# A change to a kernel

A Trainium2 kernel in Tile for eight cores. Each change is traced through the code before it is run; then its result is given, and at the end why.

## The inputs

From the reference program:

~~~python
D_MODEL = 1024
BATCH = 1
SEQ = 512
DEPTH = 1
CHUNK = 64
Q_BLOCK = 128
N_META = 16
SB_HEADS = 8
SB_HEAD_DIM = 64
GLA_HEADS = 4
GLA_HEAD_DK = 128
GLA_HEAD_DV = 256
GATE_RANK = 16
GATE_TAU = 16.0
D_FF = 2816
CONV_W = 3
N_BRANCHES = 2
EPS = 1e-6
SB_WIDTH = SB_HEADS * SB_HEAD_DIM
GLA_K_WIDTH = GLA_HEADS * GLA_HEAD_DK
GLA_V_WIDTH = GLA_HEADS * GLA_HEAD_DV
IN_WIDTHS = (SB_WIDTH, SB_WIDTH, SB_WIDTH, GLA_K_WIDTH, GLA_K_WIDTH, GLA_V_WIDTH, GLA_V_WIDTH, GATE_RANK, N_BRANCHES * D_MODEL)
IN_TOTAL = 3 * SB_WIDTH + 2 * GLA_K_WIDTH + 2 * GLA_V_WIDTH + GATE_RANK + N_BRANCHES * D_MODEL
kernel_name = "hybrid_stickbreak_gla_convffn_block"
_drawn_inputs = setup_float32
def setup_float32(seed: int = 0) -> dict:
    key = jax.random.key(0)
    ks = jax.random.split(key, 20)
    f32 = jnp.float32
    def nrm(k, shape, scale):
        return jax.random.normal(k, shape, f32) * scale
    def gain(k, n):
        return 1.0 + 0.02 * jax.random.normal(k, (DEPTH, n), f32)
    return {
        "x": nrm(ks[0], (BATCH, SEQ, D_MODEL), 1.0),
        "meta_tokens": nrm(ks[1], (N_META, D_MODEL), 1.0),
        "norm_mix_pre": gain(ks[2], D_MODEL),
        "w_in": nrm(ks[3], (DEPTH, D_MODEL, IN_TOTAL), D_MODEL ** -0.5),
        "w_gk_up": nrm(ks[4], (DEPTH, GATE_RANK, GLA_K_WIDTH), GATE_RANK ** -0.5),
        "b_gk": nrm(ks[5], (DEPTH, GLA_K_WIDTH), 0.1),
        "gla_head_norm": gain(ks[6], GLA_HEAD_DV),
        "w_sb_out": nrm(ks[7], (DEPTH, SB_WIDTH, D_MODEL), SB_WIDTH ** -0.5),
        "w_gla_out": nrm(ks[8], (DEPTH, GLA_V_WIDTH, D_MODEL), GLA_V_WIDTH ** -0.5),
        "w_o": nrm(ks[9], (DEPTH, D_MODEL, D_MODEL), D_MODEL ** -0.5),
        "norm_mix_post": gain(ks[10], D_MODEL),
        "norm_ffn_pre": gain(ks[11], D_MODEL),
        "w_ffn_up": nrm(ks[12], (DEPTH, D_MODEL, D_FF), D_MODEL ** -0.5),
        "w_ffn_gate": nrm(ks[13], (DEPTH, D_MODEL, D_FF), D_MODEL ** -0.5),
        "conv_w": nrm(ks[14], (DEPTH, CONV_W, D_FF), CONV_W ** -0.5),
        "conv_b": nrm(ks[15], (DEPTH, D_FF), 0.02),
        "w_ffn_down": nrm(ks[16], (DEPTH, D_FF, D_MODEL), D_FF ** -0.5),
        "norm_ffn_post": gain(ks[17], D_MODEL),
    }
def setup_float32(seed=0):
    import zlib
    import numpy as np
    out = dict(_drawn_inputs(seed))
    spreads = {}
    factors = {'gla_head_norm': 4.892,
     'norm_mix_post': 3.547,
     'norm_ffn_pre': 3.407,
     'conv_b': 4.79,
     'norm_ffn_post': 4.973}
    for name, (base, spread) in spreads.items():
        noise = np.random.default_rng([zlib.crc32(name.encode()), seed]).standard_normal(out[name].shape)
        drawn = base * np.exp(spread * noise) if base else spread * noise
        out[name] = __import__('jax').numpy.asarray(drawn.astype(out[name].dtype))
    for name, factor in factors.items():
        out[name] = (out[name] * factor).astype(out[name].dtype)
    return out
def setup_inputs():
    return {k: jnp.asarray(v).astype(jnp.bfloat16) for k, v in setup_float32(0).items()}
~~~

## The kernel

This version passes the check below. Lines that stand in the diff are not repeated here, as marked.

~~~python
from concourse import mybir, bass
from concourse.masks import make_identity
F = mybir.ActivationFunctionType
A = mybir.AluOpType
G = [list(range(8))]
ALL = ("core_a", "core_b", "hbm")
def input_shard_spec():
    return {
        "w_gk_up": (None, None, ("core_a", "core_b")),
        "b_gk": (None, ("core_a", "core_b")),
        "gla_head_norm": (None, "hbm"),
        "w_ffn_up": (None, None, ALL),
        "w_ffn_gate": (None, None, ALL),
        "conv_w": (None, None, ALL),
        "conv_b": (None, ALL),
    }
def kernel(tc, ins, outs):
    nc = tc.nc
    bf = mybir.dt.bfloat16
    f32 = mybir.dt.float32
    V, S, P, T = nc.vector, nc.scalar, nc.gpsimd, nc.tensor
    out = outs[0]
# ... lines 23 to 39 stand in the diff
        V.memset(negtri[:], -1.0)
        P.affine_select(out=negtri[:], in_=negtri[:], pattern=[[-1, 128]], compare_op=A.is_ge, fill=0.0, base=0, channel_multiplier=1)
        smask = sb([128, 128], bf, "smask")
        V.memset(smask[:], 0.0)
        P.affine_select(out=smask[:], in_=smask[:], pattern=[[1, 128]], compare_op=A.is_ge, fill=-1e30, base=-1, channel_multiplier=-1)
        cmask = sb([128, 128], bf, "cmask")
        V.memset(cmask[:], 1.0)
        P.affine_select(out=cmask[:], in_=cmask[:], pattern=[[1, 128]], compare_op=A.is_ge, fill=0.0, base=0, channel_multiplier=-1)
        V.memset(cmask[0:64, 64:128], 0.0)
        pairm = sb([128, 2, 64], f32, "pairm")
        V.tensor_copy(pairm[0:64, 0, :], ident[0:64, 0:64])
        V.tensor_copy(pairm[0:64, 1, :], ident[0:64, 0:64])
        V.tensor_copy(pairm[64:128, 0, :], ident[64:128, 64:128])
        V.tensor_copy(pairm[64:128, 1, :], ident[64:128, 64:128])
        epsc = sb([128, 1], f32, "epsc")
# ... lines 55 to 62 stand in the diff
            xt.append(t)
            if j == 0:
                nc.sync.dma_start(out=t[16:128, :], in_=x[0, 0:112, :])
                S.dma_start(out=t[0:16, :], in_=ins["meta_tokens"][:, :])
# ... lines 67 to 86 stand in the diff
        for nm, off, n in groups:
            wcol[nm] = (c0, n)
            c0 += n
        wsl = {}
        for nm, off, n in groups:
            if nm in ("k", "gv"):
                continue
# ... lines 94 to 111 stand in the diff
        for w, nm in ((wsb, "w_sb_out"), (wgl, "w_gla_out"), (wo, "w_o")):
            for i in range(2 if nm == "w_sb_out" else 4):
                nc.sync.dma_start(out=w[:, 2 * i:2 * i + 2, :], in_=ins[nm][0, 256 * i:256 * i + 256, :].rearrange("(k p) c -> p k c", p=128))
        wup = sb([128, 8, 352], bf, "wup")
        wga = sb([128, 8, 352], bf, "wga")
        for w, nm in ((wup, "w_ffn_up"), (wga, "w_ffn_gate")):
            for i in range(2):
                nc.sync.dma_start(out=w[:, 4 * i:4 * i + 4, :], in_=ins[nm][0, 512 * i:512 * i + 512, :].rearrange("(k p) c -> p k c", p=128))
        MT = [(0, 128), (128, 128), (256, 96)]
        crow = sb([12, 128], bf, "crow")
        V.memset(crow[:], 0.0)
        for m, (m0, mn) in enumerate(MT):
            nc.sync.dma_start(out=crow[4 * m:4 * m + 3, 0:mn], in_=ins["conv_w"][0, :, m0:m0 + mn])
            nc.sync.dma_start(out=crow[4 * m + 3:4 * m + 4, 0:mn], in_=ins["conv_b"][0:1, m0:m0 + mn])
# ... lines 126 to 132 stand in the diff
            if m < 2:
                t = sb([128, 8, 1024], bf, f"wd{m}")
                wd.append([t[:, r, :] for r in range(8)])
                for i in range(4):
                    nc.sync.dma_start(out=t[0:mn, 2 * i:2 * i + 2, :], in_=src[m0:m0 + mn, 2 * i:2 * i + 2, :])
            else:
                ts = [sb([128, 1024], bf, f"wd2_{r}", ["x0", "x1", "x2", "x3", "x4", "w_gq", "w_gk", "w_gr"][r]) for r in range(8)]
# ... lines 140 to 146 stand in the diff
            ssq = pool.tile([128, 1], f32, name="ssq", tag="ssq", bufs=5)
            S.activation(junk[0:n, :], xt[j][0:n, :], F.Square, accum_out=ssq[0:n, :])
            lg = pool.tile([128, 1], f32, name="lg", tag="lg", bufs=5)
            S.activation(lg[0:n, :], ssq[0:n, :], F.Ln, scale=1.0 / 1024, bias=epsc[0:n, :])
            rs = pool.tile([128, 1], f32, name="rs", tag="rs", bufs=5)
            S.activation(rs[0:n, :], lg[0:n, :], F.Exp, scale=-0.5)
            dg = pool.tile([128, 128], bf, name="dg", tag="dg", bufs=5)
            V.tensor_scalar(dg[0:n, 0:n], ident[0:n, 0:n], rs[0:n, :], None, A.mult)
            for hf in range(2):
                pt = ps("p", 5)
                for k in range(4):
                    T.matmul(pt[:, 128 * k:128 * k + n], lhsT=xt[j][0:n, 128 * (4 * hf + k):128 * (4 * hf + k) + 128], rhs=dg[0:n, 0:n], start=True, stop=True)
# ... lines 159 to 164 stand in the diff
                pt = ps("p", 5)
                for k in range(8):
# ... lines 167 to 180 stand in the diff
            T.matmul(pt[:, 0:tn], lhsT=gku[:], rhs=glr[:, t0:t0 + tn], start=True, stop=True)
            S.activation(sp[:, t0:t0 + tn], pt[:, 0:tn], F.Softplus, scale=-1.0, bias=nbgk[:])
        zb = [ps("z", 3) for _ in range(3)]
        ZP = [(0, 0, 512, 0, 0), (1, 128, 400, 1, 0), (0, 512, 16, 1, 400), (2, 256, 272, 2, 0), (3, 384, 144, 2, 272), (4, 512, 16, 2, 416)]
# ... lines 185 to 192 stand in the diff
                    continue
                kk = kn(j)
                diag = q0 == 128 * j
                T.matmul(zb[b][0:kk, o:o + n], lhsT=kT[:, 128 * j:128 * j + kk], rhs=qT[:, q0:q0 + n], start=(o == 0), stop=False, skip_group_check=True)
                if diag:
                    T.matmul(zb[b][0:kk, o:o + kk], lhsT=ident[0:kk, 0:kk], rhs=smask[0:kk, 0:kk], start=False, stop=False, skip_group_check=True)
            if b < 2:
                S.activation(spz[:, b, 0:BW[b]], zb[b][:, 0:BW[b]], F.Softplus)
# ... lines 201 to 215 stand in the diff
        V.tensor_copy(mid[:, 0:8], C[:, 0:512].rearrange("p (c t) -> p c t", c=8)[:, :, 31])
        V.tensor_copy(mid[:, 8:9], C[:, 519:520])
        D = sb([128, 528], f32, "D")
        V.tensor_tensor(D[:, 0:512].rearrange("p (c t) -> p c t", c=8), C[:, 0:512].rearrange("p (c t) -> p c t", c=8), mid[:, 0:8].unsqueeze(2).broadcast_to([128, 8, 64]), A.subtract)
        V.tensor_scalar(D[:, 512:528], C[:, 512:528], mid[:, 8:9], None, A.subtract)
        V.tensor_scalar(D[:], D[:], 640.0, -640.0, A.min, A.max)
        eq = sb([128, 528], f32, "eq")
        ek = sb([128, 528], f32, "ek")
        S.activation(eq[:], D[:], F.Exp, scale=-1.0 / 16)
        S.activation(ek[:], D[:], F.Exp, scale=1.0 / 16)
        dm = sb([128, 8], f32, "dm")
# ... lines 227 to 232 stand in the diff
                    continue
                kk = kn(j)
                T.matmul(zb[b][0:kk, o:o + n], lhsT=negtri[0:kk, 0:kk], rhs=spz[0:kk, b, o:o + n], start=False, stop=False, skip_group_check=True)
                for (j2, q2, n2, b2, o2) in ZP:
                    if j2 <= j:
                        continue
                    lo, hi = max(q0, q2), min(q0 + n, q2 + n2)
                    if lo >= hi:
                        continue
                    k2 = kn(j2)
                    T.matmul(zb[b][0:kk, o + lo - q0:o + hi - q0], lhsT=negone[0:k2, 0:kk], rhs=spz[0:k2, b2, o2 + lo - q2:o2 + hi - q2], start=False, stop=False, skip_group_check=True)
            if b < 2:
                S.activation(wz[:, b, 0:BW[b]], zb[b][:, 0:BW[b]], F.Exp)
# ... lines 246 to 255 stand in the diff
        ptk = ps("p", 5, [128, 512], bf)
        for j in range(4):
            T.transpose(ptk[:, 128 * j:128 * j + 128], kt[:, 128 * j:128 * j + 128], ident[:])
        V.tensor_copy(ktok[:].rearrange("p a b -> p (a b)"), ptk[:])
        pa = ps("p", 5)
        pa4 = ps("p", 5)
        for j in range(5):
            n = kn(j)
            T.matmul((pa[0:n, 128 * j:128 * j + n] if j < 4 else pa4[0:n, 0:n]), lhsT=kt[:, 128 * j:128 * j + n], rhs=qt[:, 128 * j:128 * j + n], start=True, stop=True, skip_group_check=True)
        att = sb([128, 5, 128], bf, "att")
        V.tensor_tensor(att[:, 0:4, :], pa[:].rearrange("p (a b) -> p a b", a=4), cmask[:].unsqueeze(1).broadcast_to([128, 4, 128]), A.mult)
        V.tensor_tensor(att[0:16, 4, 0:16], pa4[0:16, 0:16], cmask[0:16, 0:16], A.mult)
        U = sb([128, 8, 128], f32, "U")
        Tb = sb([128, 8, 128], bf, "Tb")
        pb = [ps("p", 5) for _ in range(2)]
        for c in range(8):
            b0 = 64 * (c % 2)
            T.matmul(pb[c % 2][:, 128 * (c // 2):128 * (c // 2) + 128], lhsT=ktok[b0:b0 + 64, c // 2, :], rhs=vt[b0:b0 + 64, c // 2, 64:192], start=True, stop=True, skip_group_check=True)
        for c in range(8):
            bc = pb[c % 2][:, 128 * (c // 2):128 * (c // 2) + 128]
            if c == 0:
                V.tensor_copy(U[:, 0, :], bc)
# ... lines 278 to 283 stand in the diff
            for (j, q0, n, b, o) in ZP:
                lo, hi = max(q0, t0), min(q0 + n, t0 + tn)
                if lo >= hi:
                    continue
                kk = kn(j)
                for cg in range(2):
                    T.matmul(po[hi_][64 * cg:64 * cg + 64, lo - t0:hi - t0], lhsT=vt[0:kk, j, 0:64], rhs=wz[0:kk, b, o + lo - q0:o + hi - q0], start=(lo == t0 and j == 0), stop=False, skip_group_check=True)
# ... lines 291 to 308 stand in the diff
        poo = [ps("p", 5) for _ in HALF]
        def pieces(c):
            a, b = 64 * c, 64 * c + (64 if c < 8 else 16)
            r = []
            for hi_, (t0, tn) in enumerate(HALF):
                lo, hi = max(a, t0), min(b, t0 + tn)
                if lo < hi:
                    r.append((hi_, lo, hi))
            return r
        for hf in range(2):
            for j in range(5):
                n = kn(j)
                t0, tn = HALF[hf]
                lo, hi = max(128 * j, t0), min(128 * j + n, t0 + tn)
                if lo < hi:
                    T.matmul(poo[hf][:, lo - t0:hi - t0], lhsT=vt[0:n, j, 64:192], rhs=att[0:n, j, lo - 128 * j:hi - 128 * j], start=(lo == t0), stop=False, skip_group_check=True)
            for c in range(1, 9):
                for hi_, lo, hi in pieces(c):
                    if hi_ != hf:
                        continue
                    t0 = HALF[hf][0]
                    T.matmul(poo[hf][:, lo - t0:hi - t0], lhsT=Tb[:, c - 1, :], rhs=qt[:, lo:hi], start=False, stop=False, skip_group_check=True)
# ... lines 331 to 362 stand in the diff
        V.tensor_copy(sbx[64:128], s2[64:128, 1])
        hss = sb([128, 4, 66], f32, "hss")
        o2 = orx[:, :, 66:132].rearrange("p (h b) t -> p b h t", b=2)
        V.tensor_tensor(hss[:], o2[:, 0], o2[:, 1], A.add)
        lnh = sb([128, 264], f32, "lnh")
        rsh = sb([128, 4, 66], f32, "rsh")
        S.activation(lnh[:], hss[:].rearrange("p a b -> p (a b)"), F.Ln, scale=1.0 / 256, bias=epsc[:])
        S.activation(rsh[:].rearrange("p a b -> p (a b)"), lnh[:], F.Exp, scale=-0.5)
        on = sb([128, 8, 66], bf, "on", "kt")
        V.tensor_tensor(on[:].rearrange("p (h b) t -> p h b t", b=2), orx[:, :, 0:66].rearrange("p (h b) t -> p h b t", b=2), rsh[:].unsqueeze(2).broadcast_to([128, 4, 2, 66]), A.mult)
        mp = sb([128, 8, 66], bf, "mp", "osq")
        psb = [ps("z", 3) for _ in range(2)]
        pgl = [ps("p", 5) for _ in range(2)]
        for hf in range(2):
            for m in range(4):
# ... lines 378 to 417 stand in the diff
            V.tensor_tensor(mg[:, sl, :], mg[:, sl, :], r1[:].unsqueeze(1).broadcast_to([128, 4, 66]), A.mult)
            V.tensor_tensor(h1[:, sl, :], mg[:, sl, :], xoT[:, sl, :], A.add)
            S.activation(hsq[:, sl, :], h1[:, sl, :], F.Square)
        r2 = chan_rstd(hsq, epsc, "b")
        for hf in range(2):
            sl = slice(4 * hf, 4 * hf + 4)
            V.tensor_tensor(hg[:, sl, :], h1[:, sl, :], g_fpre[:, sl].unsqueeze(2).broadcast_to([128, 4, 66]), A.mult)
        hs = [sb([128, 4, 64], bf, f"hs{i}") for i in range(2)]
        hh = sb([128, 8, 2], bf, "hh")
        for hf in range(2):
            sl = slice(4 * hf, 4 * hf + 4)
# ... lines 429 to 444 stand in the diff
        T.transpose(pcw[:, 0:12], crow[:], ident[0:12, 0:12])
        V.tensor_copy(cw[:].rearrange("p a b -> p (a b)"), pcw[:, 0:12])
        phal = ps("z", 3)
# ... lines 448 to 476 stand in the diff
            for r in range(8):
                for hf in range(2):
                    T.matmul(pd[64 * hf:64 * hf + 64, :], lhsT=arx[m][0:mn, r, :], rhs=wd[m][r][0:mn, 512 * hf:512 * hf + 512], start=(m == 0 and r == 0), stop=(m == 2 and r == 7), skip_group_check=True)
        jk = sb([128, 512], bf, "jk")
        fss = sb([128, 1], f32, "fss")
        S.activation(jk[:], pd[:], F.Square, accum_out=fss[:])
        fg = sb([128, 512], f32, "fg")
        V.tensor_tensor(fg[:], pd[:], gfp[:], A.mult)
        ppr = ps("z", 3)
        T.matmul(ppr[:, 0:1], lhsT=pairm[:].rearrange("p a b -> p (a b)"), rhs=fss[:], start=True, stop=True)
        fl = sb([128, 1], f32, "fl")
# ... lines 488 to 499 stand in the diff
~~~

## The check

Each version is built for the chip and then run in the instruction-level simulator with its race detector on. The run must end, and the outputs must be finite and agree with the reference within bounds. A version can fail by a data race, a semaphore race, a deadlock, NaN or inf, wrong values, a read of memory that it has not written, or a refusal by the build. The simulator fills memory that was never written with NaN and refuses most reads of bytes that still belong to an earlier tile. Tile gives a tile its slot at its first write; tiles of one tag take their slots in the order in which the code first writes them, while other ready work may be reordered; a deadlock over slots is found when the kernel is built.

## Change 1, to the kernel above

~~~diff
--- before.py
+++ after.py
@@ -23,17 +23,26 @@
     x = ins["x"]
     HALF = [(0, 272), (272, 256)]
     EPS = 1e-6
-    with tc.sbuf_pool(name="sb", bufs=1) as pool, tc.psum_pool(name="ps", bufs=1) as psum:
+    with tc.sbuf_pool(name="sb", bufs=1) as pool, tc.psum_pool(name="ps", bufs=1) as psum, nc.allow_low_precision(reason="gates are sent as bf16"), tc.manual_schedule(engines={mybir.EngineType.PE, mybir.EngineType.Activation}):
         def sb(shape, dt, name, tag=None):
             return pool.tile(shape, dt, name=name, tag=tag or name)
         def ps(tag, n, shape=None, dt=None):
             return psum.tile(shape or [128, 512], dt or f32, name=tag, tag=tag, bufs=n)
+        LNEXP = "natural_log_exp_and_others"
+        S.preload_act_table_set(LNEXP)
         pid = nc.sync.partition_id()
         hid = pid // 2
+        ones = sb([128, 128], bf, "ones")
+        V.memset(ones[:], 1.0)
+        onef = sb([128, 528], bf, "onef")
+        V.memset(onef[:], 1.0)
         ident = sb([128, 128], bf, "ident")
         make_identity(nc, ident[:])
-        ones = sb([128, 128], bf, "ones")
-        V.memset(ones[:], 1.0)
+        def warm(n, cols=512):
+            w = ps("p", 5)
+            for _ in range(n):
+                T.matmul(w[:, 0:cols], lhsT=ones[:], rhs=onef[:, 0:cols], start=True, stop=True)
+        warm(9)
         negone = sb([128, 128], bf, "negone")
         V.memset(negone[:], -1.0)
         negtri = sb([128, 128], bf, "negtri")
@@ -55,8 +64,6 @@
         V.memset(epsc[:], EPS)
         eps4 = sb([128, 1], f32, "eps4")
         V.memset(eps4[:], 4 * EPS)
-        onef = sb([128, 528], bf, "onef")
-        V.memset(onef[:], 1.0)
         xt = []
         for j in range(5):
             t = sb([128, 1024], bf, f"x{j}")
@@ -67,20 +74,14 @@
             else:
                 n = 128 if j < 4 else 16
                 nc.sync.dma_start(out=t[0:n, :], in_=x[0, 128 * j - 16:128 * j - 16 + n, :])
-        vrow = sb([26, 128], bf, "vrow")
-        vcol = sb([128, 26], f32, "vcol")
-        S.dma_start(out=vrow[0:8, :], in_=ins["norm_mix_pre"][0].rearrange("(k p) -> k p", p=128))
-        S.dma_start(out=vrow[24:25, :], in_=ins["b_gk"][0:1, :])
-        S.dma_start(out=vrow[25:26, :], in_=ins["gla_head_norm"][0:1, :])
-        S.dma_start(out=vrow[8:16, :], in_=ins["norm_mix_post"][0].rearrange("(k p) -> k p", p=128))
-        S.dma_start(out=vrow[16:24, :], in_=ins["norm_ffn_pre"][0].rearrange("(k p) -> k p", p=128))
-        pvc = ps("p", 5, [128, 512], bf)
-        T.transpose(pvc[:, 0:26], vrow[:], ident[0:26, 0:26])
-        V.tensor_copy(vcol[:], pvc[:, 0:26])
-        g_pre, g_post, g_fpre = vcol[:, 0:8], vcol[:, 8:16], vcol[:, 16:24]
+        gprow = sb([8, 128], bf, "gprow")
+        vrow = sb([18, 128], bf, "vrow")
+        S.dma_start(out=gprow[:], in_=ins["norm_mix_pre"][0].rearrange("(k p) -> k p", p=128))
+        S.dma_start(out=vrow[16:17, :], in_=ins["b_gk"][0:1, :])
+        nc.sync.dma_start(out=vrow[17:18, :], in_=ins["gla_head_norm"][0:1, :])
         win = ins["w_in"]
-        groups = [("glr", 4608, 16), ("q", 64 * pid, 64), ("k", 512 + 64 * pid, 64), ("v", 1024 + 64 * pid, 64),
-                  ("gv", 2560 + 128 * pid, 128), ("gq", 1536 + 128 * hid, 128), ("gk", 2048 + 128 * hid, 128),
+        groups = [("q", 64 * pid, 64), ("k", 512 + 64 * pid, 64), ("glr", 4608, 16), ("v", 1024 + 64 * pid, 64),
+                  ("gv", 2560 + 128 * pid, 128), ("gk", 2048 + 128 * hid, 128), ("gq", 1536 + 128 * hid, 128),
                   ("gr", 3584 + 128 * pid, 128), ("gs", 4624 + 128 * pid, 128), ("gg", 5648 + 128 * pid, 128)]
         wcol = {}
         c0 = 0
@@ -94,18 +95,18 @@
             n2 = {"q": 128, "v": 192}.get(nm, n)
             wsl[nm] = sb([128, 8, n2], bf, "w_" + nm)
         wsl["k"], wsl["gv"] = wsl["q"], wsl["v"]
+        gku = sb([16, 128], bf, "gku")
         for nm, off, n in groups:
+            if nm == "gv":
+                nc.sync.dma_start(out=gku[:], in_=ins["w_gk_up"][0])
+            if nm == "gr":
+                xo = sb([66, 1024], bf, "xo")
+                nc.sync.dma_start(out=xo[0:64, :], in_=x[0, bass.ds(64 * pid, 64), :])
+                nc.sync.dma_start(out=xo[64:66, :], in_=ins["meta_tokens"][14:16, :])
+                nc.sync.dma_start(out=vrow[0:8, :], in_=ins["norm_mix_post"][0].rearrange("(k p) -> k p", p=128))
+                nc.sync.dma_start(out=vrow[8:16, :], in_=ins["norm_ffn_pre"][0].rearrange("(k p) -> k p", p=128))
             o0 = 64 if nm in ("k", "gv") else 0
             nc.sync.dma_start(out=wsl[nm][:, :, o0:o0 + n], in_=win[0, :, bass.ds(off, n)].rearrange("(k p) c -> p k c", p=128))
-        gku = sb([16, 128], bf, "gku")
-        S.dma_start(out=gku[:], in_=ins["w_gk_up"][0])
-        nbgk = sb([128, 1], f32, "nbgk")
-        V.tensor_scalar(nbgk[:], vcol[:, 24:25], -1.0, None, A.mult)
-        hghn = sb([128, 1], f32, "hghn")
-        V.tensor_scalar(hghn[:], vcol[:, 25:26], 0.5, None, A.mult)
-        xo = sb([66, 1024], bf, "xo")
-        nc.sync.dma_start(out=xo[0:64, :], in_=x[0, bass.ds(64 * pid, 64), :])
-        S.dma_start(out=xo[64:66, :], in_=ins["meta_tokens"][14:16, :])
         wsb = sb([128, 4, 1024], bf, "wsb")
         wgl = sb([128, 8, 1024], bf, "wgl")
         wo = sb([128, 8, 1024], bf, "wo")
@@ -126,7 +127,7 @@
         cw = sb([128, 3, 4], f32, "cw")
         gfp = sb([128, 512], bf, "gfp")
         for hf in range(2):
-            S.dma_start(out=gfp[64 * hf:64 * hf + 64, :], in_=ins["norm_ffn_post"][0:1, 512 * hf:512 * hf + 512].broadcast_to([64, 512]))
+            nc.sync.dma_start(out=gfp[64 * hf:64 * hf + 64, :], in_=ins["norm_ffn_post"][0:1, 512 * hf:512 * hf + 512].broadcast_to([64, 512]))
         wd = []
         for m, (m0, mn) in enumerate(MT):
             src = ins["w_ffn_down"][0].rearrange("(r q) c -> q r c", q=352)
@@ -140,7 +141,12 @@
                 wd.append([t[:] for t in ts])
                 for r in range(8):
                     nc.sync.dma_start(out=ts[r][0:mn, :], in_=src[m0:m0 + mn, r, :])
+        pvc = ps("z", 3, [128, 512], bf)
+        T.transpose(pvc[:, 0:8], gprow[:], ident[0:8, 0:8])
+        g_pre = sb([128, 8], f32, "g_pre")
+        V.tensor_copy(g_pre[:], pvc[:, 0:8])
         hnT = sb([128, 8, 528], bf, "hnT")
+        dgs = []
         for j in range(5):
             n = 128 if j < 4 else 16
             junk = pool.tile([128, 1024], bf, name="junk", tag="junk", bufs=1)
@@ -159,6 +165,7 @@
                 V.tensor_tensor(hnT[:, 4 * hf:4 * hf + 4, 128 * j:128 * j + n],
                                 pt[:].rearrange("p (k t) -> p k t", k=4)[:, :, 0:n],
                                 g_pre[:, 4 * hf:4 * hf + 4].unsqueeze(2).broadcast_to([128, 4, n]), A.mult)
+        S.preload_act_table(F.Softplus)
         def projT(nm, m):
             res = []
             for (t0, tn) in HALF:
@@ -167,14 +174,37 @@
                     T.matmul(pt[0:m, 0:tn], lhsT=wsl[nm][:, k, 0:m], rhs=hnT[:, k, t0:t0 + tn], start=(k == 0), stop=(k == 7))
                 res.append((pt, t0, tn))
             return res
-        glr = sb([16, 528], bf, "glr")
-        for pt, t0, tn in projT("glr", 16):
-            V.tensor_copy(glr[:, t0:t0 + tn], pt[0:16, 0:tn])
         qT = sb([64, 528], bf, "qT")
         kT = sb([64, 528], bf, "kT")
         for pt, t0, tn in projT("q", 128):
             S.activation(qT[:, t0:t0 + tn], pt[0:64, 0:tn], F.Copy, scale=0.125)
             V.tensor_copy(kT[:, t0:t0 + tn], pt[64:128, 0:tn])
+        glr = sb([16, 528], bf, "glr")
+        pgr = ps("p", 5)
+        for k in range(8):
+            for i in range(4):
+                T.matmul(pgr[32 * i:32 * i + 16, 0:132], lhsT=wsl["glr"][:, k, 0:16], rhs=hnT[:, k, 132 * i:132 * i + 132], start=(k == 0), stop=(k == 7), tile_position=(0, 32 * i))
+        for i in range(4):
+            V.tensor_copy(glr[:, 132 * i:132 * i + 132], pgr[32 * i:32 * i + 16, 0:132])
+        vcol = sb([128, 18], f32, "vcol")
+        pvc = ps("z", 3, [128, 512], bf)
+        T.transpose(pvc[:, 0:18], vrow[:], ident[0:18, 0:18])
+        V.tensor_copy(vcol[:], pvc[:, 0:18])
+        g_post, g_fpre, ghn = vcol[:, 0:8], vcol[:, 8:16], vcol[:, 17:18]
+        nbgk = sb([128, 1], f32, "nbgk")
+        V.tensor_scalar(nbgk[:], vcol[:, 16:17], -1.0, None, A.mult)
+        vt = sb([128, 5, 192], bf, "vt")
+        def kn(j):
+            return 128 if j < 4 else 16
+        def vproj(js):
+            pt = ps("p", 5)
+            for u, j in enumerate(js):
+                n = kn(j)
+                for k in range(8):
+                    T.matmul(pt[0:n, 192 * u:192 * u + 192], lhsT=hnT[:, k, 128 * j:128 * j + n], rhs=wsl["v"][:, k, :], start=(k == 0), stop=(k == 7))
+            n = kn(js[0])
+            V.tensor_copy(vt[0:n, js[0]:js[0] + len(js), :], pt[0:n, 0:192 * len(js)].rearrange("p (u c) -> p u c", u=len(js)))
+        vproj((0, 1))
         sp = sb([128, 528], f32, "sp")
         for t0, tn in HALF:
             pt = ps("p", 5)
@@ -185,8 +215,6 @@
         BW = [512, 416, 432]
         spz = sb([128, 3, 512], bf, "spz")
         wz = sb([128, 3, 512], bf, "wz")
-        def kn(j):
-            return 128 if j < 4 else 16
         for b in range(3):
             for (j, q0, n, bb, o) in ZP:
                 if bb != b:
@@ -201,15 +229,9 @@
             else:
                 S.activation(spz[:, b, 0:416], zb[b][:, 0:416], F.Softplus)
                 S.activation(spz[0:16, b, 416:432], zb[b][0:16, 416:432], F.Softplus)
-        vt = sb([128, 5, 192], bf, "vt")
-        for i, js in enumerate(((0, 1), (2, 3), (4,))):
-            pt = ps("p", 5)
-            for u, j in enumerate(js):
-                n = kn(j)
-                for k in range(8):
-                    T.matmul(pt[0:n, 192 * u:192 * u + 192], lhsT=hnT[:, k, 128 * j:128 * j + n], rhs=wsl["v"][:, k, :], start=(k == 0), stop=(k == 7))
-            n = kn(js[0])
-            V.tensor_copy(vt[0:n, js[0]:js[0] + len(js), :], pt[0:n, 0:192 * len(js)].rearrange("p (u c) -> p u c", u=len(js)))
+        vproj((2, 3))
+        vproj((4,))
+        S.preload_act_table_set(LNEXP)
         C = sb([128, 528], f32, "C")
         V.tensor_tensor_scan(C[:], onef[:], sp[:], 0.0, A.mult, A.add)
         mid = sb([128, 9], f32, "mid")
@@ -227,6 +249,10 @@
         V.tensor_tensor(dm[:], mid[:, 1:9], mid[:, 0:8], A.subtract)
         en = sb([128, 8], f32, "en")
         S.activation(en[:], dm[:], F.Exp, scale=-1.0 / 16)
+        qt = sb([128, 528], bf, "qt")
+        kt = sb([128, 528], bf, "kt")
+        for pt, t0, tn in projT("gk", 128):
+            V.tensor_tensor(kt[:, t0:t0 + tn], pt[:, 0:tn], ek[:, t0:t0 + tn], A.mult)
         for b in range(3):
             for (j, q0, n, bb, o) in ZP:
                 if bb != b:
@@ -246,10 +272,6 @@
             else:
                 S.activation(wz[:, b, 0:416], zb[b][:, 0:416], F.Exp)
                 S.activation(wz[0:16, b, 416:432], zb[b][0:16, 416:432], F.Exp)
-        qt = sb([128, 528], bf, "qt")
-        kt = sb([128, 528], bf, "kt")
-        for pt, t0, tn in projT("gk", 128):
-            V.tensor_tensor(kt[:, t0:t0 + tn], pt[:, 0:tn], ek[:, t0:t0 + tn], A.mult)
         for pt, t0, tn in projT("gq", 128):
             V.scalar_tensor_tensor(qt[:, t0:t0 + tn], pt[:, 0:tn], 128.0 ** -0.5, eq[:, t0:t0 + tn], A.mult, A.mult)
         ktok = sb([128, 4, 128], bf, "ktok")
@@ -278,6 +300,18 @@
             else:
                 V.scalar_tensor_tensor(U[:, c, :], U[:, c - 1, :], en[:, c - 1:c], bc, A.mult, A.add)
             S.activation(Tb[:, c, :], U[:, c, :], F.Identity, scale=en[:, c:c + 1])
+        er = sb([128, 528], f32, "tr")
+        sr = sb([128, 528], f32, "sr")
+        for pt, t0, tn in projT("gr", 128):
+            S.activation(er[:, t0:t0 + tn], pt[:, 0:tn], F.Exp, scale=-1.0)
+            V.tensor_scalar(er[:, t0:t0 + tn], er[:, t0:t0 + tn], 1.0, None, A.add)
+            V.reciprocal(er[:, t0:t0 + tn], er[:, t0:t0 + tn])
+            V.tensor_tensor(sr[:, t0:t0 + tn], er[:, t0:t0 + tn], pt[:, 0:tn], A.mult)
+        xoT = sb([128, 8, 66], bf, "xoT")
+        pxo = ps("p", 5, [128, 8, 66], bf)
+        for k in range(8):
+            T.transpose(pxo[:, k, :], xo[:, 128 * k:128 * k + 128], ident[0:66, 0:66])
+        V.tensor_copy(xoT[:], pxo[:])
         sbs = sb([128, 8, 66], bf, "sbs")
         po = [ps("z", 3) for _ in HALF]
         for hi_, (t0, tn) in enumerate(HALF):
@@ -291,18 +325,6 @@
         V.tensor_copy(sbs[:, 0:4, 0:64], po[0][:, 16:272].rearrange("p (r t) -> p r t", r=4))
         V.tensor_copy(sbs[:, 4:8, 0:64], po[1][:, 0:256].rearrange("p (r t) -> p r t", r=4))
         V.tensor_copy(sbs[:, :, 64:66], po[0][:, 14:16].unsqueeze(1).broadcast_to([128, 8, 2]))
-        tr_ = sb([128, 528], f32, "tr")
-        sr = sb([128, 528], f32, "sr")
-        for pt, t0, tn in projT("gr", 128):
-            S.activation(tr_[:, t0:t0 + tn], pt[:, 0:tn], F.Tanh, scale=0.5)
-            V.scalar_tensor_tensor(sr[:, t0:t0 + tn], tr_[:, t0:t0 + tn], 1.0, pt[:, 0:tn], A.add, A.mult)
-        gts = sb([128, 8, 132], bf, "gts")
-        for gi, nm in enumerate(("gs", "gg")):
-            tg = sb([128, 528], f32, "tg" + nm)
-            for pt, t0, tn in projT(nm, 128):
-                S.activation(tg[:, t0:t0 + tn], pt[:, 0:tn], F.Tanh, scale=0.5)
-            V.tensor_scalar(gts[:, :, 66 * gi:66 * gi + 64], tg[:, 16:528].rearrange("p (r t) -> p r t", r=8), 1.0, None, A.add)
-            V.tensor_scalar(gts[:, :, 66 * gi + 64:66 * gi + 66], tg[:, 14:16].unsqueeze(1).broadcast_to([128, 8, 2]), 1.0, None, A.add)
         os_ = sb([128, 8, 132], bf, "os")
         osq = sb([128, 528], bf, "osq")
         CH = [(0, 0, 64)]
@@ -331,32 +353,43 @@
             t0, tn = HALF[hf]
             S.activation(osq[:, t0:t0 + tn], poo[hf][:, 0:tn], F.Square)
             x0 = 16 if hf == 0 else 0
-            V.scalar_tensor_tensor(os_[:, 4 * hf:4 * hf + 4, 0:64], poo[hf][:, x0:x0 + 256].rearrange("p (r t) -> p r t", r=4), hghn[:], sr[:, t0 + x0:t0 + x0 + 256].rearrange("p (r t) -> p r t", r=4), A.mult, A.mult)
+            V.scalar_tensor_tensor(os_[:, 4 * hf:4 * hf + 4, 0:64], poo[hf][:, x0:x0 + 256].rearrange("p (r t) -> p r t", r=4), ghn, sr[:, t0 + x0:t0 + x0 + 256].rearrange("p (r t) -> p r t", r=4), A.mult, A.mult)
             if hf == 0:
                 hal = sb([128, 2], f32, "hal")
-                V.scalar_tensor_tensor(hal[:], poo[0][:, 14:16], hghn[:], sr[:, 14:16], A.mult, A.mult)
+                V.scalar_tensor_tensor(hal[:], poo[0][:, 14:16], ghn, sr[:, 14:16], A.mult, A.mult)
                 V.tensor_copy(os_[:, :, 64:66], hal[:].unsqueeze(1).broadcast_to([128, 8, 2]))
             pss = ps("z", 3)
             T.matmul(pss[:, 0:tn], lhsT=ones[:], rhs=osq[:, t0:t0 + tn], start=True, stop=True)
             V.tensor_copy(os_[:, 4 * hf:4 * hf + 4, 66:130], pss[:, x0:x0 + 256].rearrange("p (r t) -> p r t", r=4))
             if hf == 0:
                 V.tensor_copy(os_[:, :, 130:132], pss[:, 14:16].unsqueeze(1).broadcast_to([128, 8, 2]))
-        xoT = sb([128, 8, 66], bf, "xoT")
-        pxo = ps("z", 3, [128, 8, 66], bf)
-        for k in range(8):
-            T.transpose(pxo[:, k, :], xo[:, 128 * k:128 * k + 128], ident[0:66, 0:66])
-        V.tensor_copy(xoT[:], pxo[:])
+        grx = sb([128, 8, 132], bf, "grx")
+        srx = sb([128, 8, 66], bf, "srx")
+        orx = sb([128, 8, 132], bf, "orx")
+        PAT = "R P S F -> S P R F"
         def a2a(dst, src):
             with tc.collective(replica_groups=G, shared_outs=[dst], sems=1) as cc:
                 (r,) = cc.sems
-                cc.remote_dma_broadcast_einops(dst, src, remote_sem=r, rearrange="R P S F -> S P R F")
+                cc.remote_dma_broadcast_einops(dst, src, remote_sem=r, rearrange=PAT)
                 cc.wait_inc(r, 16, acquire=[dst])
-        grx = sb([128, 8, 132], bf, "grx")
-        srx = sb([128, 8, 66], bf, "srx")
-        orx = sb([128, 8, 132], bf, "orx")
-        a2a(grx[:], gts[:])
-        a2a(srx[:], sbs[:])
-        a2a(orx[:], os_[:])
+        gts = sb([128, 8, 132], bf, "gts")
+        with tc.collective(replica_groups=G, shared_outs=[srx[:], orx[:], grx[:]], sems=3) as cc:
+            cc.remote_dma_broadcast_einops(srx[:], sbs[:], remote_sem=cc.sems[0], rearrange=PAT)
+            cc.remote_dma_broadcast_einops(orx[:], os_[:], remote_sem=cc.sems[1], rearrange=PAT)
+            cc.wait_inc(cc.sems[0], 16, acquire=[srx[:]])
+            cc.wait_inc(cc.sems[1], 16, acquire=[orx[:]])
+            for gi, nm in enumerate(("gs", "gg")):
+                eg = sb([128, 528], f32, "tg" + nm)
+                for hf, (pt, t0, tn) in enumerate(projT(nm, 128)):
+                    S.activation(eg[:, t0:t0 + tn], pt[:, 0:tn], F.Exp, scale=-1.0)
+                    V.tensor_scalar(eg[:, t0:t0 + tn], eg[:, t0:t0 + tn], 1.0, None, A.add)
+                    x0 = 16 if hf == 0 else t0
+                    V.reciprocal(gts[:, 4 * hf:4 * hf + 4, 66 * gi:66 * gi + 64], eg[:, x0:x0 + 256].rearrange("p (r t) -> p r t", r=4))
+                    if hf == 0:
+                        V.reciprocal(eg[:, 0:2], eg[:, 14:16])
+                        V.tensor_copy(gts[:, :, 66 * gi + 64:66 * gi + 66], eg[:, 0:2].unsqueeze(1).broadcast_to([128, 8, 2]))
+            cc.remote_dma_broadcast_einops(grx[:], gts[:], remote_sem=cc.sems[2], rearrange=PAT)
+            cc.wait_inc(cc.sems[2], 16, acquire=[grx[:]])
         sbx = sb([128, 4, 66], bf, "sbx")
         s2 = srx[:].rearrange("p (h b) t -> p b h t", b=2)
         V.tensor_copy(sbx[0:64], s2[0:64, 0])
@@ -378,40 +411,46 @@
                 mb = 4 * hf + m
                 for k in range(4):
                     T.matmul(psb[hf][:, 66 * m:66 * m + 66], lhsT=wsb[:, k, 128 * mb:128 * mb + 128], rhs=sbx[:, k, :], start=(k == 0), stop=(k == 3), skip_group_check=True)
-        for hf in range(2):
+        ysb = sb([128, 8, 66], bf, "ysb")
+        ygl = sb([128, 8, 66], bf, "ygl")
+        for hf in range(2):
+            S.activation(ysb[:, 4 * hf:4 * hf + 4, :], psb[hf][:, 0:264].rearrange("p (a b) -> p a b", a=4), F.Copy)
             for m in range(4):
                 mb = 4 * hf + m
                 for k in range(8):
                     T.matmul(pgl[hf][:, 66 * m:66 * m + 66], lhsT=wgl[:, k, 128 * mb:128 * mb + 128], rhs=on[:, k, :], start=(k == 0), stop=(k == 7), skip_group_check=True)
-            t1 = sb([128, 4, 66], f32, f"t1{hf}")
-            t2 = sb([128, 4, 66], f32, f"t2{hf}")
-            V.tensor_tensor(t1[:], psb[hf][:, 0:264].rearrange("p (a b) -> p a b", a=4), grx[:, 4 * hf:4 * hf + 4, 0:66], A.mult)
-            V.tensor_tensor(t2[:], pgl[hf][:, 0:264].rearrange("p (a b) -> p a b", a=4), grx[:, 4 * hf:4 * hf + 4, 66:132], A.mult)
-            V.tensor_tensor(mp[:, 4 * hf:4 * hf + 4, :], t1[:], t2[:], A.add)
+            S.activation(ygl[:, 4 * hf:4 * hf + 4, :], pgl[hf][:, 0:264].rearrange("p (a b) -> p a b", a=4), F.Copy)
+        for hf in range(2):
+            sl = slice(4 * hf, 4 * hf + 4)
+            V.tensor_tensor(ysb[:, sl, :], ysb[:, sl, :], grx[:, sl, 0:66], A.mult)
+            V.tensor_tensor(ygl[:, sl, :], ygl[:, sl, :], grx[:, sl, 66:132], A.mult)
+            V.tensor_tensor(mp[:, sl, :], ysb[:, sl, :], ygl[:, sl, :], A.add)
+        warm(4)
         pmx = [ps("p", 5) for _ in range(2)]
         msq = sb([128, 8, 66], bf, "msq", "qT")
-        mg = sb([128, 8, 66], f32, "mg", "tggs")
-        for hf in range(2):
-            for m in range(4):
-                mb = 4 * hf + m
-                for k in range(8):
-                    T.matmul(pmx[hf][:, 66 * m:66 * m + 66], lhsT=wo[:, k, 128 * mb:128 * mb + 128], rhs=mp[:, k, :], start=(k == 0), stop=(k == 7), skip_group_check=True)
-            v4 = pmx[hf][:, 0:264].rearrange("p (a b) -> p a b", a=4)
-            S.activation(msq[:, 4 * hf:4 * hf + 4, :], v4, F.Square)
-            V.tensor_tensor(mg[:, 4 * hf:4 * hf + 4, :], v4, g_post[:, 4 * hf:4 * hf + 4].unsqueeze(2).broadcast_to([128, 4, 66]), A.mult)
+        mg = sb([128, 8, 66], bf, "mg")
+        for kh in range(2):
+            for hf in range(2):
+                for m in range(4):
+                    mb = 4 * hf + m
+                    for k in range(4 * kh, 4 * kh + 4):
+                        T.matmul(pmx[hf][:, 66 * m:66 * m + 66], lhsT=wo[:, k, 128 * mb:128 * mb + 128], rhs=mp[:, k, :], start=(k == 0 and m == 0), stop=(k == 7), skip_group_check=True)
+                if kh == 1:
+                    v4 = pmx[hf][:, 0:264].rearrange("p (a b) -> p a b", a=4)
+                    S.activation(msq[:, 4 * hf:4 * hf + 4, :], v4, F.Square)
+                    V.tensor_tensor(mg[:, 4 * hf:4 * hf + 4, :], v4, g_post[:, 4 * hf:4 * hf + 4].unsqueeze(2).broadcast_to([128, 4, 66]), A.mult)
         def chan_rstd(sq, eps, nm):
             pr = ps("z", 3)
             for k in range(8):
                 T.matmul(pr[:, 0:66], lhsT=ones[:], rhs=sq[:, k, :], start=(k == 0), stop=(k == 7))
             ln = sb([128, 66], f32, "ln" + nm)
-            rr = sb([128, 66], f32, "rr" + nm)
+            rr = sb([128, 66], bf, "rr" + nm)
             S.activation(ln[:], pr[:, 0:66], F.Ln, scale=1.0 / 1024, bias=eps[:])
             S.activation(rr[:], ln[:], F.Exp, scale=-0.5)
             return rr
-        r1 = chan_rstd(msq, eps4, "a")
-        h1 = sb([128, 8, 66], f32, "h1", "sr")
-        h1b = sb([128, 8, 66], bf, "h1b", "qt")
-        hg = sb([128, 8, 66], f32, "hg", "tggg")
+        r1 = chan_rstd(msq, epsc, "a")
+        h1 = sb([128, 8, 66], bf, "h1", "qt")
+        hg = sb([128, 8, 66], bf, "hg")
         hsq = sb([128, 8, 66], bf, "hsq", "kT")
         for hf in range(2):
             sl = slice(4 * hf, 4 * hf + 4)
@@ -429,16 +468,16 @@
             V.tensor_tensor(hs[hf][:], hg[:, sl, 0:64], r2[:, 0:64].unsqueeze(1).broadcast_to([128, 4, 64]), A.mult)
         V.tensor_tensor(hh[:], hg[:, :, 64:66], r2[:, 64:66].unsqueeze(1).broadcast_to([128, 8, 2]), A.mult)
         hrx = [sb([128, 8, 4, 64], bf, f"hrx{i}", ["wz", "U"][i]) for i in range(2)]
-        for hf in range(2):
-            with tc.collective(replica_groups=G, shared_outs=[hrx[hf][:]], sems=1) as cc:
-                (r,) = cc.sems
-                cc.remote_dma_broadcast_einops(hrx[hf][:].rearrange("p r k t -> p r (k t)"), hs[hf][:].rearrange("p k t -> p (k t)"), remote_sem=r, repeat="R p f -> S p R f")
-                cc.wait_inc(r, 16, acquire=[hrx[hf][:]])
-        V.tensor_copy(h1b[:], h1[:])
+        with tc.collective(replica_groups=G, shared_outs=[hrx[0][:], hrx[1][:]], sems=2) as cc:
+            for hf in range(2):
+                cc.remote_dma_broadcast_einops(hrx[hf][:].rearrange("p r k t -> p r (k t)"), hs[hf][:].rearrange("p k t -> p (k t)"), remote_sem=cc.sems[hf], repeat="R p f -> S p R f")
+            for hf in range(2):
+                cc.wait_inc(cc.sems[hf], 16, acquire=[hrx[hf][:]])
+        S.preload_act_table(F.Gelu_apprx_tanh)
         pht = ps("z", 3, [128, 512], bf)
         for k in range(8):
             hf = k // 4
-            T.transpose(pht[64 * hf:64 * hf + 64, 128 * (k % 4):128 * (k % 4) + 128], h1b[:, k, 0:64], ident[:])
+            T.transpose(pht[64 * hf:64 * hf + 64, 128 * (k % 4):128 * (k % 4) + 128], h1[:, k, 0:64], ident[:])
         h1t = sb([128, 512], bf, "h1t")
         V.tensor_copy(h1t[:], pht[:])
         pcw = ps("z", 3, [128, 512], bf)
@@ -448,29 +487,63 @@
         for m, (m0, mn) in enumerate(MT):
             for k in range(8):
                 T.matmul(phal[0:mn, 2 * m:2 * m + 2], lhsT=wup[:, k, m0:m0 + mn], rhs=hh[:, k, :], start=(k == 0), stop=(k == 7), skip_group_check=True)
-        arx = []
-        for m, (m0, mn) in enumerate(MT):
-            pu = ps("p", 5)
-            pg = ps("p", 5)
-            for pt, w in ((pu, wup), (pg, wga)):
-                for k in range(8):
-                    T.matmul(pt[0:mn, :].rearrange("p (r t) -> p r t", r=8), lhsT=w[:, k, m0:m0 + mn], rhs=hrx[k // 4][:, :, k % 4, :], start=(k == 0), stop=(k == 7))
-            ux = pool.tile([128, 514], bf, name="ux", tag="ux", bufs=2)
-            S.activation(ux[0:mn, 2:514], pu[0:mn, :], F.Copy)
-            V.tensor_copy(ux[0:mn, 0:2], phal[0:mn, 2 * m:2 * m + 2])
+        warm(2)
+        arx = [sb([128, 8, 64], bf, f"arx{m}") for m in range(3)]
+        acs = [sb([128, 8, 64], bf, f"ac{m}") for m in range(3)]
+        V.memset(acs[2][96:128], 0.0)
+        hal = sb([128, 3, 2], f32, "uhal")
+        V.tensor_copy(hal[:, 0:2, :].rearrange("p a b -> p (a b)"), phal[:, 0:4])
+        V.tensor_copy(hal[0:96, 2, :], phal[0:96, 4:6])
+        ges = [None] * 3
+        pgs = [None] * 3
+        def mmF(pt, w, m, ks):
+            m0, mn = MT[m]
+            for k in ks:
+                T.matmul(pt[0:mn, :].rearrange("p (r t) -> p r t", r=8), lhsT=w[:, k, m0:m0 + mn], rhs=hrx[k // 4][:, :, k % 4, :], start=(k == 0), stop=(k == 7), skip_group_check=True)
+        def conv(m, pu):
+            mn = MT[m][1]
             y = sb([128, 512], f32, "y", ["sp", "C", "D"][m])
-            V.tensor_scalar(y[0:mn, :], ux[0:mn, 0:512], cw[0:mn, m, 0:1], cw[0:mn, m, 3:4], A.mult, A.add)
-            V.scalar_tensor_tensor(y[0:mn, :], ux[0:mn, 1:513], cw[0:mn, m, 1:2], y[0:mn, :], A.mult, A.add)
-            V.scalar_tensor_tensor(y[0:mn, :], ux[0:mn, 2:514], cw[0:mn, m, 2:3], y[0:mn, :], A.mult, A.add)
-            ge = sb([128, 512], f32, "ge", ["eq", "ek", "tr"][m])
-            S.activation(ge[0:mn, :], y[0:mn, :], F.Gelu_apprx_tanh)
-            ac = sb([128, 8, 64], bf, f"ac{m}")
-            if mn < 128:
-                V.memset(ac[96:128], 0.0)
-            V.tensor_tensor(ac[0:mn].rearrange("p r t -> p (r t)"), ge[0:mn, :], pg[0:mn, :], A.mult)
-            rx = sb([128, 8, 64], bf, f"arx{m}")
-            a2a(rx[:], ac[:])
-            arx.append(rx)
+            S.activation(y[0:mn, :], pu[0:mn, :], F.Identity, scale=cw[0:mn, m, 2:3], bias=cw[0:mn, m, 3:4])
+            V.scalar_tensor_tensor(y[0:mn, 0:1], hal[0:mn, m, 1:2], cw[0:mn, m, 1:2], y[0:mn, 0:1], A.mult, A.add)
+            V.scalar_tensor_tensor(y[0:mn, 0:2], hal[0:mn, m, 0:2], cw[0:mn, m, 0:1], y[0:mn, 0:2], A.mult, A.add)
+            V.scalar_tensor_tensor(y[0:mn, 1:512], pu[0:mn, 0:511], cw[0:mn, m, 1:2], y[0:mn, 1:512], A.mult, A.add)
+            V.scalar_tensor_tensor(y[0:mn, 2:512], pu[0:mn, 0:510], cw[0:mn, m, 0:1], y[0:mn, 2:512], A.mult, A.add)
+            return y
+        def gelu(m, y):
+            mn = MT[m][1]
+            ges[m] = sb([128, 512], f32, "ge", ["eq", "ek", "tr"][m])
+            S.activation(ges[m][0:mn, :], y[0:mn, :], F.Gelu_apprx_tanh)
+        with tc.collective(replica_groups=G, shared_outs=[a[:] for a in arx], sems=3) as cc:
+            def fin(m):
+                mn = MT[m][1]
+                V.tensor_tensor(acs[m][0:mn].rearrange("p r t -> p (r t)"), ges[m][0:mn, :], pgs[m][0:mn, :], A.mult)
+                cc.remote_dma_broadcast_einops(arx[m][:], acs[m][:], remote_sem=cc.sems[m], rearrange=PAT)
+            pus = [ps("p", 5), ps("p", 5), None]
+            pgs[0] = ps("p", 5)
+            mmF(pus[0], wup, 0, range(4))
+            mmF(pgs[0], wga, 0, range(4))
+            mmF(pus[1], wup, 1, range(4))
+            mmF(pus[0], wup, 0, range(4, 8))
+            y0 = conv(0, pus[0])
+            mmF(pgs[0], wga, 0, range(4, 8))
+            gelu(0, y0)
+            fin(0)
+            mmF(pus[1], wup, 1, range(4, 8))
+            y1 = conv(1, pus[1])
+            pus[2] = ps("p", 5)
+            mmF(pus[2], wup, 2, range(8))
+            gelu(1, y1)
+            y2 = conv(2, pus[2])
+            pgs[1] = ps("p", 5)
+            mmF(pgs[1], wga, 1, range(8))
+            fin(1)
+            gelu(2, y2)
+            pgs[2] = ps("p", 5)
+            mmF(pgs[2], wga, 2, range(8))
+            fin(2)
+            S.preload_act_table_set(LNEXP)
+            for m in range(3):
+                cc.wait_inc(cc.sems[m], 16, acquire=[arx[m][:]])
         pd = ps("z", 3)
         nmm = 0
         for m, (m0, mn) in enumerate(MT):
@@ -488,12 +561,15 @@
         fr = sb([128, 1], f32, "fr")
         S.activation(fl[:], ppr[:, 0:1], F.Ln, scale=1.0 / 1024, bias=epsc[:])
         S.activation(fr[:], fl[:], F.Exp, scale=-0.5)
-        fo = sb([128, 512], bf, "fo")
-        V.scalar_tensor_tensor(fo[:], fg[:], fr[:], h1t[:], A.mult, A.add)
-        frx = sb([128, 8, 512], bf, "frx", "hnT")
-        with tc.collective(replica_groups=G, shared_outs=[frx[:]], sems=1) as cc:
-            (r,) = cc.sems
-            cc.remote_dma_broadcast_einops(frx[:], fo[:], remote_sem=r, repeat="R p f -> S p R f")
-            cc.wait_inc(r, 16, acquire=[frx[:]])
-        for hf in range(2):
-            nc.sync.dma_start(out=out[0, :, 512 * hf:512 * hf + 512].rearrange("(r t) c -> t r c", r=8), in_=frx[64 * hf:64 * hf + 64, :, :])
+        fo = [sb([128, 256], bf, f"fo{i}") for i in range(2)]
+        frx = [sb([128, 8, 256], bf, f"frx{i}", ["hnT", "y4"][i]) for i in range(2)]
+        with tc.collective(replica_groups=G, shared_outs=[a[:] for a in frx], sems=2) as cc:
+            for i in range(2):
+                sl = slice(256 * i, 256 * i + 256)
+                V.scalar_tensor_tensor(fo[i][:], fg[:, sl], fr[:], h1t[:, sl], A.mult, A.add)
+                cc.remote_dma_broadcast_einops(frx[i][:], fo[i][:], remote_sem=cc.sems[i], repeat="R p f -> S p R f")
+            for i in range(2):
+                cc.wait_inc(cc.sems[i], 16, acquire=[frx[i][:]])
+                for hf in range(2):
+                    q = nc.sync if hf == 0 else S
+                    q.dma_start(out=out[0, :, 512 * hf + 256 * i:512 * hf + 256 * i + 256].rearrange("(r t) c -> t r c", r=8), in_=frx[i][64 * hf:64 * hf + 64, :, :])
~~~

### Trace

1. Hunks, in order.
   - Pool header: `tc.manual_schedule` fixes PE and Activation to code order. `allow_low_precision` is added, along with table preloads, early `ones`/`onef`, and `warm(9)` in tag "p".
   - Vectors: `vrow` is split into `gprow` [8,128] and `vrow` [18,128]. Loads move between queues; `gku` and `xo` move.
   - `gprow` is transposed through tag "z"; `glr` becomes four column tiles in one bank `pgr`; `vcol` becomes [128,18]; `vproj` is split.
   - The gk projection precedes the second `zb` round; `er`/`sr` and `xoT` move earlier.
   - Gates go from tanh to exp and reciprocal; three exchanges share one collective.
   - `ysb`/`ygl` are added; `pmx` is split over `kh`; the norm tiles become bf16; the two `hrx` exchanges share one collective.
   - FFN: conv reads PSUM directly, three sends share one collective, and the output is sent in two halves.

2. Are all `vrow` rows written before the transpose? Rows 0:8 come from norm_mix_post, 8:16 from norm_ffn_pre, 16 from b_gk and 17 from gla_head_norm, all before `T.transpose(pvc[:, 0:18], vrow[:], ident[0:18, 0:18])`. The views 0:8, 8:16, 16 and 17 match those rows. Both transposes have even bf16 counts (8 and 18). `g_pre` is written before the `xt` loop reads it.

3. `pgr`: for each k, i = 0..3 write partitions 0:16, 32:48, 64:80 and 96:112, columns 0:132, with `start=(k == 0)`. Does the start of i=1 clear the bits of i=0? The Trainium skill's PSUM page makes the cleared region the bank by the 32-partition quadrants written, and calls groups in different quadrants independent. These four are in four quadrants. The row tile is 0 for all, so the row-tile collision case does not arise. Four copies of 132 columns cover 528, so `glr` is complete before `gku` uses it. Whether a group check objects to the interleaving is not shown; each quadrant holds one group.

4. PE code order against slots ("z" 3, "p" 5).
   - Both `pvc` tiles are copied out by V before `zb` takes three "z" slots. The gk projection, now between the `zb` rounds, takes two "p" slots and needs only `ek`, whose inputs are `sp`, C and D. Activation issues `eq`, `ek`, `en` before the `wz` exps, so no wait points backward.
   - ptk, pa, pa4 and pb×2 make five. The gr projection then needs slots freed by V reads of earlier tiles, whose producers all precede it. `Tb` on Activation needs U from V, which needs pb, already issued.
   - `po` takes two "z" slots after the `wz` exps, and `pss` uses the third or a freed one.
   - gs uses two "p" while `poo` holds two; gg's pair reuses freed slots.
   - FFN first writes: warm, pus0, pgs0, pus1, pus2, pgs1, pgs2. The last reuses warm's or pus0's slot; pus0 is read by `conv(0)`, already queued. No cycle appears.

5. Activation order in the FFN is y0 identity, gelu 0, y1, gelu 1, y2, gelu 2, then the table preload. y1 needs pus1 and y2 needs pus2, each issued on PE without waiting for a later Activation instruction. `S.dma_start` for outputs is last; the early S loads wait on no compute.

6. Gate scale. Old gates were tanh+1, twice the sigmoid, matched by `eps4`; new gates are 1/(1+exp(-x)) with `epsc`, which normalises alike. Old `sr` was twice silu with `hghn` halved; the new form is silu with `ghn`. Consistent.

7. `eg` in halves: hf=0 writes 0:272 and reads 16:272; hf=1 has x0 = 272 and reads 272:528. `V.reciprocal(eg[:, 0:2], eg[:, 14:16])` overwrites columns 0:2, whose old values nothing later reads. `gts` columns 0:64 and 64:66 for gi=0, then 66:130 and 130:132, are all filled before the send.

8. First collective: can `wait_inc` on sems 0 and 1 starve the third send? Each core sends `sbs` and `os_` ahead of those waits, and neither depends on a received tile. Each semaphore is waited once for 16 and has its own destination. The reads of srx, orx and grx follow their `acquire`.

9. `pmx`: for kh=0, hf=0, m=0, k=0 start clears the bank; m=1 at k=0 has start false and finds clear bits in columns 66:132, so it overwrites. kh=1, k=4 finds set bits and adds. Group m=3 ends at column 264. The hf=1 bank behaves the same. Readers run only under `kh == 1`.

10. Conv: `y = w2*pu[t]+b`; t=0 adds w1*hal[1]; t=0,1 add w0*hal[0], w0*hal[1]; 1:512 adds w1*pu[0:511]; 2:512 adds w0*pu[0:510]. This equals the old three taps over `ux`. `hal[0:96, 2, :]` covers the 96 rows of m=2. Each instruction has one PSUM tensor input, and `cw` scalars are f32. `phal` still runs complete groups one after another.

11. Reused tags: h1 needs 8·66·2 = 1056 bytes, equal to qt. Each hrx half needs 4096, and U has 4096. frx0 needs 4096 in hnT, whose last readers are gs/gg. y4 is a new 4096-byte tag. Could space run out? New mg, hg, ysb, ygl, y4 total about 8.3 KB, while t1/t2 (4224) and ux (2056) leave, so growth is small. ge tags eq, ek, tr have no reader left by then.

12. `acs[2][96:128]` is zeroed and 0:96 written in `fin(2)`, so the whole tile is defined before sending. mmF with k 0..3 reads only hrx[0], but both acquires precede anyway. Is the second output half ordered? `frx[i]` is read by its stores after `wait_inc(cc.sems[i], 16, acquire=[frx[i][:]])`. The column ranges 512·hf+256·i tile 0..1024 once.

13. Precision: mg, h1, hg and rstd in bf16 add rounding of a few thousandths; the bound is not printed. This is the residual risk for values. The riskiest new access is the interleaved `pgr` bank, closed by `tile_position=(0, 32 * i)` with separate quadrants; next is the fixed PE order, closed by the slot count in step 4. No fault was found, so a pass is forecast.

Verdict before the run: it passes the check (chance of passing: 80 in 100).

### Result

The version passed the check.

## Why change 1 passed

A near version read memory that it had not written, or went out of bounds:

~~~text
concourse.bass_interp.WorkerFailure: Worker process crashed during simulation: 1 (exit code 1), 2 (exit code 1), 3 (exit code 1), 4 (exit code 1), 5 (exit code 1), 6 (exit code 1), 7 (exit code 1), 8 (exit code 1)
Worker 1 raised RuntimeError: Attempt to read data for psum tensor z_1056 (id: 58) accessed memory that's potentially conflicting with
- z_1012 (line 30, id: 55)
(The other workers' errors are in this exception's `raised`, and on stderr.)
~~~

From that version to this one:

~~~diff
--- before.py
+++ after.py
@@ -493,5 +493,6 @@
         V.memset(acs[2][96:128], 0.0)
         hal = sb([128, 3, 2], f32, "uhal")
-        V.tensor_copy(hal[:].rearrange("p a b -> p (a b)"), phal[:, 0:6])
+        V.tensor_copy(hal[:, 0:2, :].rearrange("p a b -> p (a b)"), phal[:, 0:4])
+        V.tensor_copy(hal[0:96, 2, :], phal[0:96, 4:6])
         ges = [None] * 3
         pgs = [None] * 3
~~~

The place most easily broken is the halo copy out of `phal`. The last FFN block has `MT[2] = (256, 96)`, so `T.matmul(phal[0:mn, 2 * m:2 * m + 2], ...)` with m = 2 writes columns 4:6 on partitions 0:96 only. Partitions 96:128 of those two columns are never written under this tile.

The near version read them: `V.tensor_copy(hal[:].rearrange("p a b -> p (a b)"), phal[:, 0:6])`. Its run stopped with a read of `z_1056` that conflicts with `z_1012`: bytes of the "z" slot that still belong to an earlier tile. The message names no instruction; the two versions differ only in this copy, and the only "z" tile it reads is `phal`, so `z_1056` is `phal`.

The passing version copies `phal[:, 0:4]`, which the m = 0 and m = 1 matmuls write on all 128 partitions, and then `phal[0:96, 4:6]`. The unwritten rows 96:128 of `hal[:, 2, :]` are not read later, because `conv` uses `hal[0:mn, m, ...]` with mn = 96.

The deciding rule comes from the message and the stated check: most reads, this copy's among them, must stay within bytes written under the tile that now holds the slot.

The trace in hindsight. Step 10 decided it: "`hal[0:96, 2, :]` covers the 96 rows of m=2", though it did not name the stale rows as the danger, and step 13 ranked `pgr` first.

Step 10's "Each instruction has one PSUM tensor input" holds only as at most one: the two that read `hal` take none, since `hal` and `y` are in SBUF.

Step 3's group-check doubt and step 13's bf16 doubt are settled for this check; chip behaviour was not run.

To carry over. When a copy gathers columns from a PSUM tile whose last block fills fewer partitions, check that each column range is read only on the partitions its matmul wrote.
